# A change to a kernel

A Trainium2 kernel in raw Bass. Each change is traced through the code before it is run; then its result is given, and at the end why.

## The inputs

From the reference program:

~~~python
D_MODEL = 2048
BATCH = 1
SEQ = 256
DEPTH = 1
DEC_BATCH = 1
DEC_SEQ = 64
PAST_LEN = 128
CHUNK = 64
N_PAST_CHUNKS = 8
A_REACH = N_PAST_CHUNKS * CHUNK
HEAD_DIM = 128
H_A = 8
H_B = 8
W_A = H_A * HEAD_DIM
W_B = H_B * HEAD_DIM
REL_CLIP = 128
N_REL = 2 * REL_CLIP + 1
D_FF = 4 * D_MODEL
D_PLE = 256
Q_BLOCK = 128
RMS_EPS = 1e-6
D_IN = 3 * W_A + 3 * W_B + H_B + 2 * D_MODEL
SPLITS = [int(s) for s in np.cumsum([W_A, W_A, W_A, W_B, W_B, W_B, H_B, D_MODEL])]
SCALE = HEAD_DIM ** -0.5
NEG = -1e30
kernel_name = 'hybrid_chunkband_fox_stream_step'
_drawn_inputs = setup_inputs
def setup_inputs(seed: int = 0) -> dict:
    key = jax.random.key(seed)
    ks = jax.random.split(key, 32)
    f32 = jnp.float32
    la = min(A_REACH, PAST_LEN)
    def nrm(k, shape, scale=1.0):
        return jax.random.normal(k, shape, f32) * scale
    def gain(k, shape):
        return 1.0 + 0.05 * jax.random.normal(k, shape, f32)
    return {
        'x_prompt': nrm(ks[0], (BATCH, SEQ, D_MODEL)),
        'x_sample': nrm(ks[1], (DEC_BATCH, DEC_SEQ, D_MODEL)),
        'p_prompt': nrm(ks[2], (DEPTH, BATCH, SEQ, D_PLE)),
        'p_sample': nrm(ks[3], (DEPTH, DEC_BATCH, DEC_SEQ, D_PLE)),
        'cache_a_k': nrm(ks[4], (DEPTH, DEC_BATCH, la, H_A, HEAD_DIM)),
        'cache_a_v': nrm(ks[5], (DEPTH, DEC_BATCH, la, H_A, HEAD_DIM)),
        'cache_b_k': nrm(ks[6], (DEPTH, DEC_BATCH, PAST_LEN, H_B, HEAD_DIM)),
        'cache_b_v': nrm(ks[7], (DEPTH, DEC_BATCH, PAST_LEN, H_B, HEAD_DIM)),
        'cache_b_logf': jax.nn.log_sigmoid(3.0 + nrm(ks[8], (DEPTH, DEC_BATCH, PAST_LEN, H_B))),
        'g_mix': gain(ks[9], (DEPTH, D_MODEL)),
        'w_in': nrm(ks[10], (DEPTH, D_MODEL, D_IN), D_MODEL ** -0.5),
        'b_f': 3.0 + 0.5 * jax.random.normal(ks[11], (DEPTH, H_B), f32),
        'rel_bias': nrm(ks[12], (DEPTH, H_A, N_REL), 0.1),
        'w_a_proj': nrm(ks[13], (DEPTH, W_A, D_MODEL), W_A ** -0.5),
        'w_b_proj': nrm(ks[14], (DEPTH, W_B, D_MODEL), W_B ** -0.5),
        'w_o': nrm(ks[15], (DEPTH, D_MODEL, D_MODEL), D_MODEL ** -0.5),
        'g_mlp': gain(ks[16], (DEPTH, D_MODEL)),
        'w_up': nrm(ks[17], (DEPTH, D_MODEL, D_FF), D_MODEL ** -0.5),
        'w_down': nrm(ks[18], (DEPTH, D_FF, D_MODEL), D_FF ** -0.5),
        'g_ple': gain(ks[19], (DEPTH, D_MODEL)),
        'w_ple_gate': nrm(ks[20], (DEPTH, D_MODEL, D_MODEL), D_MODEL ** -0.5),
        'w_ple_proj': nrm(ks[21], (DEPTH, D_PLE, D_MODEL), D_PLE ** -0.5),
        'g_final': gain(ks[22], (D_MODEL,)),
    }
def setup_inputs(seed=0):
    import zlib
    import numpy as np
    out = dict(_drawn_inputs(seed))
    spreads = {}
    factors = {'cache_b_logf': 20.643, 'rel_bias': 7.67, 'g_ple': 22.38}
    for name, (base, spread) in spreads.items():
        noise = np.random.default_rng([zlib.crc32(name.encode()), seed]).standard_normal(out[name].shape)
        drawn = base * np.exp(spread * noise) if base else spread * noise
        out[name] = __import__('jax').numpy.asarray(drawn.astype(out[name].dtype))
    for name, factor in factors.items():
        out[name] = (out[name] * factor).astype(out[name].dtype)
    return out
~~~

## The kernel

This version passes the check below. Parts that the changes do not touch are left out, as marked.

~~~python
import numpy as np
import concourse.bass as bass
from concourse import mybir
F32 = mybir.dt.float32
F32R = mybir.dt.float32r
ALU = mybir.AluOpType
ACT = mybir.ActivationFunctionType
AX_X = mybir.AxisListType.X
P = 128
D_MODEL = 2048
HEADS = 8
HD = 128
PAST = 128
NEW = 64
SEQ = 256
TOK = NEW + SEQ
KEYS = PAST + TOK
KB = D_MODEL // P
D_FF = 4 * D_MODEL
QUARTERS = D_FF // D_MODEL
D_PLE = 256
CHUNK = 64
SLAB_KB = 8
SLAB = SLAB_KB * P
SLOTS = 4
EPS = 1e-6
SCALE = HD ** -0.5
NEG = -1e30
REL_CLIP = 128
BIAS_ROW = 384
S0, S1 = 0, PAST + NEW
P0, P1, P2 = S1, S1 + P, S1 + P + SEQ
UNITS = 2 * HEADS
T_UNIT = 0
T_MERGE = T_UNIT + 3 * UNITS
T_OUT = T_MERGE + 3 * KB
T_FF = T_OUT + KB
T_PLE = T_FF + QUARTERS * 2 * KB
T_GATE = T_PLE + 2
T_END = T_GATE + KB
MIX, MLP, PLE, FINAL = range(4)
HEAD = 3
HEAD_SLABS = [2 * t for t in range(HEAD)] + [2 * t + 1 for t in range(HEAD)]
HEAD_BANKS = (2, 3, 0)
X_CHUNKS = ((0, 1), (1, 1), (2, 2), (4, 4), (8, 4), (12, 4))
HALF_BLOCKS = SLAB_KB // 2
HALF_SLAB = SLAB // 2
WF_GROUPS = 4
WF_STEP = P // WF_GROUPS
LAST_TOK = TOK - 2 * P
Y_BLOCKS = 4
HALF_KB = KB // 2
Y_PIECES = ((0, 0), (0, 1), (1, 0), (1, 1), (2, 0), (2, 1), (0, 2), (0, 3), (1, 2), (1, 3))
Y_COLS = (0, D_MODEL, 2 * D_MODEL)
Y_BANKS = (0, 1, 6, 7, 4 + (T_GATE + KB - 1) % 2)
SUM_BANKS = (2, 3, 4 + T_GATE % 2)
class Panel:
    def __init__(self, first, stride=0, turn=0):
        self.first, self.stride, self.turn = first, stride, turn
        self.half = first % 2
    def plus(self, n):
        return Panel(self.first + n, self.stride, self.turn)
    def count(self, per=1, add=0):
        fixed = per * self.first + add
        return fixed + self.turn * (per * self.stride) if self.stride else fixed
    def loads(self):
        fixed = 16 * (self.first // 2 + 1)
        return fixed + self.turn * (8 * self.stride) if self.stride else fixed
class Unit:
    def __init__(self, head, mixer):
        self.head, self.mixer = head, mixer
    def count(self, per=1, add=0):
        return self.head * (2 * per) + (per * self.mixer + add)
def hybrid_layer(nc, io):
    from contextlib import ExitStack
    with ExitStack() as ctx:
        def sb(name, shape, dt=F32):
            return ctx.enter_context(nc.sbuf_tensor(name, shape, dt))
        def sem(name):
            return ctx.enter_context(nc.semaphore(name))
        def under(name, shape, dt=F32):
            guard = nc.sbuf_tensor(name, shape, dt)
            t = guard.__enter__()
            guard.__exit__(None, None, None)
            return t
# ... lines 86 to 102 left out
        rstd = sb("rstd", [P, TOK])
# ... lines 104 to 127 left out
        banks = ctx.enter_context(nc.psum_tensor("banks", [P, 8, 512], F32))
        SCORES, SAMPLE, VALUES, TURNED = 4, 5, 6, 7
        SUMS = VALUES
        GATE_BANK = 4
        FORGET = SAMPLE
        o_acc = banks[:, VALUES, 0:TOK]
        bias_rows = nc.dram_tensor("bias_rows", [HEADS, P, 2 * P], F32).ap()
        f_rows = nc.dram_tensor("f_rows", [HEADS, KEYS], F32).ap()
        def blk(t, n, count=1):
            return t[:, bass.ds(n * TOK, count * TOK)]
        def tm(n, count=1):
            return tmp[:, n * TOK:(n + count) * TOK]
        def squares(c):
            return ple_part[:, c * 4 * TOK:(c + 1) * 4 * TOK]
        def gain(which, n):
            return gains[:, bass.ds(n + which * KB, 1)]
        def f32(ap):
            return ap.bitcast(F32)
        LF_TOKENS = (0, P, TOK - P)
        def lf_col(n):
            return lf_cols[:, n * 3 * HEADS:(n + 1) * 3 * HEADS]
        def lf_turned():
            return banks[:, TURNED, 0:3 * HEADS]
        def lf_back():
            return banks[0:HEADS, TURNED, P:P + TOK]
# ... lines 153 to 187 left out
        s_row_rstd = sem("row_rstd_ready")
        s_turned_y = sem("piece_turned")
        s_scaled = [sem("piece_scaled_scalar"), sem("piece_scaled_vector")]
# ... lines 191 to 224 left out
        s_stored = sem("y_stored")
        s_idle = sem("idle_operand_cleared")
        s_pass = sem("wait_passed")
        def acc_count(t, add=1):
            return t.count(1, add - (2 if t.first >= T_GATE else 0))
        def token_half(t, half):
            return t[:, half * (TOK // 2):(half + 1) * (TOK // 2)]
        def tokens_of(t, rows, block=0):
            last = block * TOK + min(rows * P + P, TOK)
            return t[:, last - P:last]
        def y_piece(n, at_bank):
            rows, group = Y_PIECES[n]
            first = Y_COLS[rows] + group * Y_BLOCKS * P
            if at_bank:
                return banks[:, Y_BANKS[n % len(Y_BANKS)], 0:Y_BLOCKS * P]
            return y_rows[:, first:first + Y_BLOCKS * P]
        def by_engine(n, e):
            return (n + 1 - e) // 2
        def after(eng, s, value):
            if not isinstance(value, int) or value > 0:
                eng.wait_ge(s, value)
        def stand(eng, s, value):
            eng.wait_ge(s, value)
            eng.sem_inc(s_pass, 1)
        block = ctx.enter_context(nc.Block())
        @block.sync
        def _(sp):
            def load_x(c):
                first, blocks = X_CHUNKS[c]
                cols = slice(first * TOK, (first + blocks) * TOK)
                sp.dma_start(h[:, cols], io["x_t"][:, cols]).then_inc(s_x[c], 16)
            def load_slab(s, slot):
                sp.dma_start(w_raw[:, slot, :], s).then_inc(s_slab[slot], 16)
            w = io["w_slabs"]
            sp.dma_start(gains_h[:, 0:4 * KB + TOK], io["gains_x"]).then_inc(s_x[0], 16)
            load_x(1)
            sp.dma_start(w_raw[:, 1, 0:HALF_SLAB], w[1][:, 0:HALF_SLAB]).then_inc(s_half[1], 16)
            load_x(3)
            for s in range(HEAD):
                sp.dma_start(w_raw[:, s, HALF_SLAB:SLAB], w[s][:, HALF_SLAB:SLAB]).then_inc(s_slab[s], 16)
            load_x(4)
            load_slab(w[3], 3)
            load_x(5)
            bf = io["b_f"]
            sp.dma_start(b_f[:, :], bass.AP(tensor=bf.tensor, offset=0, ap=[[0, P], [1, HEADS]])).then_inc(s_forget, 16)
            sp.dma_start(logf[:, 0:PAST], io["logf_cache_t"]).then_inc(s_forget, 16)
            slabs = 2 * T_END
            first = SLOTS + (slabs - SLOTS) % SLOTS
            for s in range(SLOTS, first):
                sp.wait_ge(s_wlo, s - SLOTS + 1)
                load_slab(w[s], s % SLOTS)
            with sp.Fori(0, (slabs - first) // SLOTS) as i:
                for j in range(SLOTS):
                    s = first + j
                    split = sp.snap(i * SLOTS + (s - SLOTS + 1))
                    sp.wait_ge(s_wlo, split)
                    load_slab(w[bass.ds(i * SLOTS + s, 1)].rearrange("a p n -> (a p) n"), s % SLOTS)
            for pair in range(len(Y_PIECES) // 2):
                rows, group = Y_PIECES[2 * pair]
                cols = slice(group * Y_BLOCKS * P, (group + 2) * Y_BLOCKS * P)
                src = y_rows[:, Y_COLS[rows] + cols.start:Y_COLS[rows] + cols.stop]
                sp.wait_ge(s_scaled[0], pair + 1)
                sp.wait_ge(s_scaled[1], pair + 1)
                dst = io["y"][rows * P:rows * P + P, cols] if rows < 2 else io["y_last"]
                sp.dma_start(dst, src).then_inc(s_stored, 16)
            sp.wait_ge(s_stored, 16 * (len(Y_PIECES) // 2))
        @block.tensor
        def _(pe):
            def multiply(t, hi, lo, ready=None, value=None, bank_read=False, second=None, between=None, base=0):
                pe_bank = base + t.half
                if bank_read:
                    pe.wait_ge(s_acc, t.first - 1)
                for half in range(2):
                    if half and between:
                        between()
                    pe.wait_ge(s_wlo, t.count(2, half + 1))
                    slot = 2 * t.half + half
                    for kk in range(SLAB_KB):
                        k = half * SLAB_KB + kk
                        if k == KB - 1 and ready:
                            pe.wait_ge(ready, value)
                        bank = pe_bank if second is None or half == 0 else second
                        out = banks[:, bank, 0:TOK]
                        ws = slice(kk * P, (kk + 1) * P)
                        xs = slice(k * TOK, (k + 1) * TOK)
                        lo_k, hi_k = (0, KB - 1) if second is None else (half * SLAB_KB, half * SLAB_KB + SLAB_KB - 1)
                        nc.tensor.matmul(out, w_hi[:, slot, ws], hi[:, xs], start=k == lo_k, stop=False)
                        nc.tensor.matmul(out, w_hi[:, slot, ws], lo[:, xs], start=False, stop=False)
                        mm = nc.tensor.matmul(out, w_lo[:, slot, ws], hi[:, xs], start=False, stop=k == hi_k)
                    mm.then_inc(s_mul, 1)
            def token_sums(n, value):
                pe.wait_ge(s_ssq, value)
                nc.tensor.matmul(banks[:, SUMS, 0:TOK], ones[:, :], ssq[:, :], start=True, stop=True).then_inc(s_sum, 1)
            def scores(u):
                m = u.mixer
                q, k, v = q_t[m], k_t[m], v_t[m]
                pe.wait_ge(s_acc, u.count(3, T_UNIT + 3))
                pe.wait_ge(s_ld[m], u.head * 80 + 80)
                after(pe, s_logit, u.count(2))
                nc.tensor.matmul(banks[:, SCORES, 0:P], q[:, NEW:NEW + P], k[:, S1:S1 + P], start=True, stop=True)
                nc.tensor.matmul(banks[:, SCORES, P:P + SEQ], q[:, NEW + P:TOK], k[:, S1:KEYS], start=True, stop=True)
                nc.tensor.matmul(banks[:, SAMPLE, S0:S1], q[:, 0:P], k[:, 0:S1], start=True, stop=True).then_inc(s_score, 1)
            def turn(u):
                pe.wait_ge(s_prob, u.count(3, 2))
                after(pe, s_tcopy, u.count())
                b = banks[:, TURNED, 0:3 * P]
                nc.tensor.transpose(b[:, 0:P], probs[:, P0:P1], ident[:, :])
                nc.tensor.transpose(b[:, P:2 * P], probs[:, P1:P1 + P], ident[:, :])
                nc.tensor.transpose(b[:, 2 * P:3 * P], probs[:, P1 + P:P2], ident[:, :]).then_inc(s_turn, 1)
            def attend(u):
                pe.wait_ge(s_tcopy, u.count(1, 1))
                pe.wait_ge(s_sturned, u.count(1, 1))
                pe.wait_ge(s_vrows, u.count(1, 1))
                after(pe, s_olo, u.count())
                vc = v_cache[u.mixer]
                new, first, second = (v_rows[:, j * HD:(j + 1) * HD] for j in range(3))
                nc.tensor.matmul(o_acc[:, 0:NEW], vc[:, :], probs_t[:, 0:NEW], start=True, stop=False)
                nc.tensor.matmul(o_acc[:, 0:NEW], new, probs_t[:, NEW:P], start=False, stop=True)
                nc.tensor.matmul(o_acc[:, NEW:TOK], first, probs_t[:, P:3 * P], start=True, stop=False)
                nc.tensor.matmul(o_acc[:, NEW + P:TOK], second, probs_t[:, 3 * P:4 * P], start=False, stop=True).then_inc(s_pv, 1)
            def turn_forget():
                pe.wait_ge(s_facc, 2)
                for n, first in enumerate(LF_TOKENS):
                    out = lf_turned()[:, n * HEADS:(n + 1) * HEADS]
                    tr = nc.tensor.transpose(out, tm(0)[0:HEADS, first:first + P], ident[0:HEADS, 0:HEADS])
                tr.then_inc(s_fturn, 1)
            def turn_forget_back():
                pe.wait_ge(s_fdve, 12)
                for n, first in enumerate(LF_TOKENS):
                    tr = nc.tensor.transpose(lf_back()[:, first:first + P], lf_col(1)[:, n * HEADS:(n + 1) * HEADS], ident[:, :])
                tr.then_inc(s_fback, 1)
            def mix_in(t, between=None, bank_read=False):
                multiply(t, x_hi, x_lo, between=between, bank_read=bank_read)
            def unit(t, earlier, before, turned=None):
                mix_in(t)
                if earlier:
                    attend(earlier)
                scores(before)
                mix_in(t.plus(1))
                mix_in(t.plus(2), between=turned)
            def merge(t, first=False):
                multiply(t, o_hi, o_lo, s_olo if first else None, UNITS, second=2 + t.half)
            def head_step(t, k, slot):
                out = banks[:, HEAD_BANKS[t], 0:TOK]
                ws, xs = slice(k % SLAB_KB * P, (k % SLAB_KB + 1) * P), slice(k * TOK, (k + 1) * TOK)
                nc.tensor.matmul(out, w_hi[:, slot, ws], x_hi[:, xs], start=k == 0, stop=False)
                nc.tensor.matmul(out, w_hi[:, slot, ws], x_lo[:, xs], start=False, stop=False)
                return nc.tensor.matmul(out, w_lo[:, slot, ws], x_hi[:, xs], start=False, stop=k == KB - 1)
            def forget_parts():
                for first in range(0, KB, WF_GROUPS):
                    for g in range(WF_GROUPS):
                        k = first + g
                        out = banks[g * WF_STEP:g * WF_STEP + HEADS, FORGET, 0:TOK]
                        mm = nc.tensor.matmul(out, wf[:, k * HEADS:(k + 1) * HEADS], blk(h, k), start=first == 0, stop=first + WF_GROUPS == KB)
                mm.then_inc(s_fmul, 1)
# ... lines 380 to 425 left out
            def last_scores():
                attend(Unit(HEADS - 1, 0))
                scores(last)
# ... lines 429 to 441 left out
            with pe.Fori(0, KB // 2) as i:
                for j in range(2):
                    multiply(Panel(T_OUT + j, 2, i), m_hi, m_lo, None if j else s_mlo, KB)
            def up(t, first=False):
                multiply(t, x_hi, x_lo, s_xlo if first else None, 2 * KB)
            def down(t, quarter):
                multiply(t, o_hi, o_lo, None if t.half == (T_FF + 1) % 2 else s_olo, quarter * KB + 2 * KB)
# ... lines 449 to 465 left out
            for s in range(4):
# ... lines 467 to 478 left out
                        mm = nc.tensor.matmul(out, w_lo[:, slot, ws], m_hi[:, xs], start=False, stop=k == 1)
                mm.then_inc(s_mul, 1)
            def gate(t, between=None):
                multiply(t, x_hi, x_lo, between=between, base=GATE_BANK)
            pe.wait_ge(s_pread, 3)
            gate(Panel(T_GATE), between=lambda: token_sums(2, 1 + 2 * KB))
            gate(Panel(T_GATE + 1))
            with pe.Fori(1, KB // 2) as i:
                for j in range(2):
                    gate(Panel(T_GATE + j, 2, i))
            def turn_piece(n):
                rows, group = Y_PIECES[n]
                for j in range(Y_BLOCKS):
                    block = group * Y_BLOCKS + j
                    out = banks[:, Y_BANKS[n % len(Y_BANKS)], j * P:(j + 1) * P]
                    if rows < 2:
                        tr = nc.tensor.transpose(out, tokens_of(h, rows, block), ident[:, :])
                    else:
                        nc.tensor.transpose(out, tokens_of(h, rows, block + HALF_KB), ident[:, :])
                        tr = nc.tensor.transpose(out[0:LAST_TOK], tokens_of(h, rows, block)[:, P - LAST_TOK:P], ident[:, :])
                tr.then_inc(s_turned_y, 1)
            ready_pieces = len(Y_BANKS) - 1
            pe.wait_ge(s_ssq, 3 * KB)
            row_sums = [banks[:, bank, 0:1] for bank in SUM_BANKS]
            for rows, out in enumerate(row_sums):
                nc.tensor.matmul(out, tokens_of(ssq, rows), ones[:, 0:1], start=True, stop=False)
            pe.wait_ge(s_hg, KB - 1)
            for n in range(ready_pieces):
                turn_piece(n)
            def keep_busy(count):
                for n in range(count):
                    nc.tensor.transpose(banks[:, Y_BANKS[-1], 0:P], ident[:, :], ident[:, :])
            pe.wait_ge(s_gated[0], 2)
            for rows, out in enumerate(row_sums):
                if rows == 0:
                    pe.wait_ge(s_squared, 1)
                else:
                    pe.wait_ge(s_gated[3], 1)
                mm = nc.tensor.matmul(out, tokens_of(sq, rows), ones[:, 0:1], start=False, stop=True)
                if rows == 0:
                    keep_busy(2)
            mm.then_inc(s_sum, 1)
            for n in range(ready_pieces, len(Y_PIECES)):
                if n == len(Y_BANKS) - 1:
                    keep_busy(4)
                if n >= len(Y_BANKS):
                    done = n - len(Y_BANKS)
                    pe.wait_ge(s_scaled[done % 2], by_engine(done + 1, done % 2))
                if Y_PIECES[n] in ((0, 3), (1, 3), (2, 1)):
                    pe.wait_ge(s_last_hg, 1)
                turn_piece(n)
        @block.scalar
        def _(act):
            def split_weights(t, halves=(0, 1)):
                for half in halves:
                    slot = 2 * t.half + half
                    act.wait_ge(s_slab[slot], t.loads())
                    after(act, s_mul, t.count(2, half - SLOTS + 1))
                    nc.scalar.activation(w_hi[:, slot, :], w_raw[:, slot, :], ACT.Copy).then_inc(s_whi, 1)
            def split_slab(s):
                act.wait_ge(s_slab[s % SLOTS], 16 * (s // SLOTS + 1))
                after(act, s_mul, s - SLOTS + 1)
                nc.scalar.activation(w_hi[:, s % SLOTS, :], w_raw[:, s % SLOTS, :], ACT.Copy).then_inc(s_whi, 1)
            def root(n):
                act.wait_ge(s_sum, n)
                nc.scalar.activation(mean[:, :], banks[:, SUMS, 0:TOK], ACT.Sqrt, bias=eps[:, :], scale=1.0 / D_MODEL).then_inc(s_root, 1)
            def ready_root():
                nc.scalar.activation(unused[:, :], ones[:, 0:1], ACT.Sqrt)
            def load_unit(u):
# ... lines 548 to 551 left out
                def head(t):
                    return t[bass.ds(i, 1)].rearrange("a p n -> (a p) n")
# ... lines 554 to 558 left out
                else:
                    after(act, s_bias[1], i * 3)
                    act.dma_start(f_keys[:, :], f_rows[bass.ds(i, 1), :].broadcast_to([P, KEYS])).then_inc(s_ld[1], 16)
                    act.dma_start(f_query[:, 1:3], bass.AP(tensor=f_rows.tensor, offset=i * KEYS + S1,
                                                           ap=[[1, P], [P, 2]]),
                                  allow_slow_non_contiguous=True).then_inc(s_ld[1], 16)
                    act.dma_start(f_query[0:NEW, 0:1], bass.AP(tensor=f_rows.tensor, offset=i * KEYS + PAST,
                                                               ap=[[1, NEW], [1, 1]]),
                                  allow_slow_non_contiguous=True).then_inc(s_ld[1], 16)
                act.dma_start(k_t[m][:, 0:PAST], head(io["k_cache_t"][m])).then_inc(s_ld[m], 16)
                act.dma_start(v_cache[m][:, :], head(io["v_cache"][m])).then_inc(s_ld[m], 16)
            def store_kv(u):
                m, i = u.mixer, u.head
                act.wait_ge(s_acc, u.count(3, T_UNIT + 3))
                for j, src in ((0, k_t[m][:, PAST:KEYS]), (1, v_t[m][:, NEW:NEW + TOK])):
                    out = io["kv_t"][2 * m + j][bass.ds(i, 1)].rearrange("a p n -> (a p) n")
                    act.dma_start(out, src).then_inc(s_kv[m], 16)
            def exps(u):
                after(act, s_inv, u.count())
                for n, (rows, c, a, b) in enumerate(((P, 1, P0, P1), (P, 2, P1, P2), (NEW, 0, S0, S1))):
                    act.wait_ge(s_max, u.count(3, n + 1))
                    nc.scalar.activation(probs[0:rows, a:b], probs[0:rows, a:b], ACT.Exp, bias=neg_max[0:rows, c:c + 1],
                                         accum_out=exp_sum[0:rows, c:c + 1]).then_inc(s_exp, 1)
            def copy_turned(u, number):
                act.wait_ge(s_turn, number)
                after(act, s_pv, u.count())
                nc.scalar.activation(probs_t[:, P:4 * P], banks[:, TURNED, 0:3 * P], ACT.Copy).then_inc(s_tcopy, 1)
            def split_output(u):
                stand(act, s_pv, u.count(1, 1))
                nc.scalar.activation(blk(o_hi, u.head + HEADS * u.mixer), o_acc, ACT.Copy).then_inc(s_ohi, 1)
            act.dma_start(w_raw[:, 0, 0:HALF_SLAB], io["w_slabs"][0][:, 0:HALF_SLAB]).then_inc(s_half[0], 16)
            first, blocks = X_CHUNKS[2]
            cols = slice(first * TOK, (first + blocks) * TOK)
            act.dma_start(h[:, cols], io["x_t"][:, cols]).then_inc(s_x[2], 16)
            act.dma_start(w_raw[:, 2, 0:HALF_SLAB], io["w_slabs"][2][:, 0:HALF_SLAB]).then_inc(s_half[2], 16)
            act.dma_start(wf_raw[:, :], io["w_forget"]).then_inc(s_wf, 16)
            act.wait_ge(s_const, 3)
            ready_root()
            def split_x(c):
                first, blocks = X_CHUNKS[c]
                act.wait_ge(s_x[c], 16)
                for n in range(first, first + blocks):
                    nc.scalar.activation(blk(x_hi, n), blk(h, n), ACT.Copy, scale=gain(MIX, n)).then_inc(s_xhi, 1)
            def split_first_half(s):
                act.wait_ge(s_half[s], 16)
                nc.scalar.activation(w_hi[:, s, 0:HALF_SLAB], w_raw[:, s, 0:HALF_SLAB], ACT.Copy).then_inc(s_half_hi, 1)
# ... lines 605 to 617 left out
            def square(c):
                nc.scalar.activation(squares(c), blk(h, 4 * c, 4), ACT.Square).then_inc(s_sqa, 1)
# ... lines 620 to 655 left out
            def unit(t, earlier, before, this, whole=False):
                split_weights(t.plus(2))
                split_output(earlier)
                store_kv(before)
                exps(before)
                load_unit(this)
                split_weights(t.plus(3))
                split_weights(t.plus(4), (0,))
                if whole:
                    copy_turned(before, 2)
                split_weights(t.plus(4), (1,))
# ... lines 667 to 674 left out
            def sigmoid(t, src, dst):
                act.wait_ge(s_acc, acc_count(t))
                nc.scalar.activation(tm(dst), tm(src), ACT.Sigmoid).then_inc(s_gate, 1)
            def merged(n):
                stand(act, s_merged, n + 1)
                nc.scalar.activation(blk(m_hi, n), tm(4), ACT.Copy).then_inc(s_mhi, 1)
            def merge(t, n):
                split_weights(t.plus(2))
                sigmoid(t, 0, 1)
                split_weights(t.plus(3))
                sigmoid(t.plus(1), 2, 3)
                split_weights(t.plus(4))
                merged(n)
# ... lines 688 to 711 left out
            def residual(t, n, which):
                stand(act, s_acc, acc_count(t))
                nc.scalar.activation(blk(x_hi, n), blk(h, n), ACT.Copy, scale=gain(which, n)).then_inc(s_xhi, 1)
            with act.Fori(0, KB // 2) as i:
                for j in range(2):
# ... lines 717 to 719 left out
            def hidden(t, number, n):
                split_weights(t.plus(2))
                stand(act, s_sqr, number + 1)
                nc.scalar.activation(blk(o_hi, n), tm(1), ACT.Copy).then_inc(s_ohi, 1)
            act.wait_ge(s_mul, 2 * T_FF)
            act.wait_ge(s_xlo, 2 * KB)
            act.dma_start(tm(4, 2), io["p_t"]).then_inc(s_p, 16)
            ready_root()
            split_weights(Panel(T_FF + 2))
            root(2)
            act.wait_ge(s_sqr, 1)
            nc.scalar.activation(blk(o_hi, 0), tm(1), ACT.Copy).then_inc(s_ohi, 1)
            act.wait_ge(s_p, 16)
            nc.scalar.activation(m_hi[:, 0:2 * TOK], tm(4, 2), ACT.Copy).then_inc(s_mhi, 1)
            hidden(Panel(T_FF + 1), 1, 1)
            with act.Fori(1, KB // 2) as i:
# ... lines 736 to 756 left out
            for s in range(4):
                act.wait_ge(s_mul, 2 * T_PLE + s + 1)
                g = 4 * (1 - s % 2)
                nc.scalar.activation(ple_part[:, s * 4 * TOK:(s + 1) * 4 * TOK].rearrange("p (n t) -> p n t", n=4),
                                     banks[:, g:g + 4, 0:TOK], ACT.Copy).then_inc(s_pread, 1)
                split_weights(Panel(T_PLE + 2 + s // 2), (s % 2,))
            root(3)
            def gate(t, n, ahead):
                if ahead:
                    split_weights(t.plus(2))
                sigmoid(t, 0, 1)
                stand(act, s_sq, n + (2 * KB + 1))
                nc.scalar.activation(blk(h, n), blk(h, n), ACT.Copy, scale=gain(FINAL, n)).then_inc(s_hg, 1)
            with act.Fori(0, KB // 2 - 1) as i:
                for j in range(2):
                    gate(Panel(T_GATE + j, 2, i), i * 2 + j, True)
            gate(Panel(T_GATE + KB - 2), KB - 2, False)
            for part in range(2):
                act.wait_ge(s_gated[0], part + 1)
                nc.scalar.activation(token_half(tm(1), part), token_half(tm(0), part), ACT.Sigmoid).then_inc(s_gated[1], 1)
            ready_root()
            act.wait_ge(s_sum, 4)
            sums = banks[:, SUM_BANKS[0]:SUM_BANKS[-1] + 1, 0:1].rearrange("p b n -> p (b n)")
            nc.scalar.activation(mean[:, 0:len(SUM_BANKS)], sums, ACT.Sqrt, bias=eps[:, :], scale=1.0 / D_MODEL).then_inc(s_row_root, 1)
            for n in range(0, len(Y_PIECES), 2):
                rows = Y_PIECES[n][0]
                act.wait_ge(s_row_rstd, 1 + rows // 2)
                act.wait_ge(s_turned_y, n + 1)
                nc.scalar.activation(y_piece(n, False), y_piece(n, True), ACT.Copy, scale=rstd[:, rows:rows + 1]).then_inc(s_scaled[0], 1)
            act.wait_ge(s_out, 16 * 3)
        @block.vector
        def _(dve):
            def split_weights(t, halves=(0, 1)):
                for half in halves:
                    slot = 2 * t.half + half
                    dve.wait_ge(s_whi, t.count(2, half + 1))
                    nc.vector.tensor_tensor(w_lo[:, slot, :], w_raw[:, slot, :], f32(w_hi[:, slot, :]), ALU.subtract).then_inc(s_wlo, 1)
            def summed(t, base=0):
                dve.wait_ge(s_mul, t.count(2, 2))
                return banks[:, base + t.half, 0:TOK]
            def inverse_rms(n):
                dve.wait_ge(s_root, n)
                nc.vector.reciprocal(rstd[:, :], mean[:, :]).then_inc(s_rstd, 1)
                dve.wait_ge(s_rstd, n)
            def split_input(n, which, number):
                dve.wait_ge(s_xhi, number + 1)
                nc.vector.scalar_tensor_tensor(out=blk(x_lo, n), in0=blk(h, n), scalar=gain(which, n), in1=f32(blk(x_hi, n)),
                                               op0=ALU.mult, op1=ALU.subtract).then_inc(s_xlo, 1)
            def evacuate(t, u, what, acc=None):
                acc = summed(t) if acc is None else acc
                m = u.mixer
                after(dve, s_score, u.count(1, -1))
                if what == 0:
                    nc.vector.scalar_tensor_tensor(out=q_t[m][:, :], in0=acc, scalar=SCALE, in1=rstd[:, :],
                                                   op0=ALU.mult, op1=ALU.mult).then_inc(s_acc, 1)
                    return
                after(dve, s_kv[m], u.head * 32)
                out = k_t[m][:, PAST:KEYS] if what == 1 else v_t[m][:, NEW:NEW + TOK]
                nc.vector.tensor_tensor(out, acc, rstd[:, :], ALU.mult).then_inc(s_acc, 1)
            def logits(u):
                m = u.mixer
                dve.wait_ge(s_score, u.count(1, 1))
                dve.wait_ge(s_bias[m], u.head * (2 + m) + (2 + m))
                after(dve, s_tcopy, u.count())
                after(dve, s_sturned, u.count())
                nc.vector.tensor_tensor(probs[:, P0:P2], banks[:, SCORES, 0:P2 - P0], bias[m][:, P0:P2], ALU.add).then_inc(s_logit, 1)
                nc.vector.tensor_tensor(probs[0:NEW, S0:S1], banks[0:NEW, SAMPLE, S0:S1], bias[m][0:NEW, S0:S1], ALU.add).then_inc(s_logit, 1)
                for n, (rows, c, a, b) in enumerate(((P, 1, P0, P1), (P, 2, P1, P2), (NEW, 0, S0, S1))):
                    if n != 1:
                        dve.wait_ge(s_logit, u.count(2, 1 + (n == 2)))
                    nc.vector.tensor_reduce(neg_max[0:rows, c:c + 1], probs[0:rows, a:b], AX_X, ALU.max, negate=True).then_inc(s_max, 1)
            def invert(u):
                dve.wait_ge(s_exp, u.count(3, 3))
                after(dve, s_prob, u.count(3))
                nc.vector.reciprocal(inv_sum[:, :], exp_sum[:, :]).then_inc(s_inv, 1)
            def split_output(u):
                dve.wait_ge(s_ohi, u.count(1, 1))
                n = u.head + HEADS * u.mixer
                nc.vector.tensor_tensor(blk(o_lo, n), o_acc, f32(blk(o_hi, n)), ALU.subtract).then_inc(s_olo, 1)
            def by_block(t, first, count, stride, at):
                return t[:, first:first + count * stride].rearrange("p (n c) -> p n c", n=count)[:, :, at:at + 32]
            def turn_values(u, rows=range(4)):
                if 0 in rows:
                    after(dve, s_pv, u.count())
                    dve.wait_ge(s_acc, u.count(3, T_UNIT + 3))
                for i in rows:
                    for j in range(4):
                        src = by_block(v_t[u.mixer][32 * i:32 * i + 32], 0, 3, P, 32 * j)
                        tr = nc.vector.transpose(by_block(v_rows[32 * j:32 * j + 32], 0, 3, P, 32 * i), src)
                if 3 in rows:
                    tr.then_inc(s_vrows, 1)
            def turn_prompt(u):
                dve.wait_ge(s_prob, u.count(3, 2))
                after(dve, s_pv, u.count())
                for i in range(4):
                    for j in range(4):
                        src = by_block(probs[32 * i:32 * i + 32], P0, 3, P, 32 * j)
                        tr = nc.vector.transpose(by_block(probs_t[32 * j:32 * j + 32], P, 3, P, 32 * i), src)
                tr.then_inc(s_tcopy, 1)
            def turn_sample(u):
                dve.wait_ge(s_prob, u.count(3, 3))
                after(dve, s_pv, u.count())
                for i in range(NEW // 32):
                    for j in range(4):
                        src = by_block(probs[32 * i:32 * i + 32, 32 * j:32 * j + P], 0, 2, NEW, 0)
                        tr = nc.vector.transpose(by_block(probs_t[32 * j:32 * j + 32], 0, 2, NEW, 32 * i), src)
                tr.then_inc(s_sturned, 1)
            def split_slab(s):
                dve.wait_ge(s_whi, s + 1)
                nc.vector.tensor_tensor(w_lo[:, s % SLOTS, :], w_raw[:, s % SLOTS, :], f32(w_hi[:, s % SLOTS, :]), ALU.subtract).then_inc(s_wlo, 1)
# ... lines 867 to 869 left out
            def split_x(c):
                first, blocks = X_CHUNKS[c]
                for n in range(first, first + blocks):
                    split_input(n, MIX, n)
            def split_first_half(s):
                dve.wait_ge(s_half_hi, s + 1)
                nc.vector.tensor_tensor(w_lo[:, s, 0:HALF_SLAB], w_raw[:, s, 0:HALF_SLAB], f32(w_hi[:, s, 0:HALF_SLAB]),
                                        ALU.subtract).then_inc(s_half_lo, 1)
# ... lines 878 to 909 left out
            def head_sum(t):
                dve.wait_ge(s_mul, HEAD + t + 1)
                return banks[:, HEAD_BANKS[t], 0:TOK]
# ... lines 913 to 926 left out
            def step(ins, n):
                ins.then_inc(s_fdve, 1)
                dve.wait_ge(s_fdve, n)
            split_weights(Panel(4), (1,))
            lf = [lf_col(n) for n in range(6)]
            def heads(t):
                return t.rearrange("p (n h) -> p n h", h=HEADS)
# ... lines 934 to 991 left out
            def gate_logits(t, dst, base=0):
                nc.vector.tensor_tensor(tm(dst), summed(t, base), rstd[:, :], ALU.mult).then_inc(s_acc, 1)
            def merge(t, n):
                acc = summed(t)
                dve.wait_ge(s_gate, n * 2 + 2)
                nc.vector.tensor_tensor(tm(4), acc, tm(1), ALU.mult).then_inc(s_branch, 1)
                nc.vector.tensor_tensor(tm(5), banks[:, 2 + t.half, 0:TOK], tm(3), ALU.mult).then_inc(s_acc, 1)
                dve.wait_ge(s_branch, n + 1)
                dve.wait_ge(s_acc, acc_count(t))
                nc.vector.tensor_tensor(tm(4), tm(4), tm(5), ALU.add).then_inc(s_merged, 1)
                dve.wait_ge(s_mhi, n + 1)
                nc.vector.tensor_tensor(blk(m_lo, n), tm(4), f32(blk(m_hi, n)), ALU.subtract).then_inc(s_mlo, 1)
            def merge_all(t, n):
                gate_logits(t, 0)
                split_weights(t.plus(2))
                gate_logits(t.plus(1), 2)
                split_weights(t.plus(3))
                merge(t.plus(2), n)
                split_weights(t.plus(4))
# ... lines 1011 to 1030 left out
            def add_to_h(t, n):
                nc.vector.tensor_tensor(blk(h, n), summed(t), blk(h, n), ALU.add).then_inc(s_acc, 1)
# ... lines 1033 to 1039 left out
            def hidden(t, number, n):
                acc = summed(t)
                nc.vector.scalar_tensor_tensor(out=tm(0), in0=acc, scalar=0.0, in1=rstd[:, :],
                                               op0=ALU.max, op1=ALU.mult).then_inc(s_acc, 1)
                dve.wait_ge(s_ohi, number + (UNITS + 1))
                nc.vector.tensor_tensor(blk(o_lo, n), tm(1), f32(blk(o_hi, n)), ALU.subtract).then_inc(s_olo, 1)
# ... lines 1046 to 1088 left out
            def gate(t, n, ahead):
                gate_logits(t, 0, GATE_BANK)
                if ahead:
                    split_weights(t.plus(2))
                dve.wait_ge(s_gate, n + (2 * KB + 1))
                nc.vector.tensor_tensor(tm(2), tm(1), blk(ple_part, n), ALU.mult).then_inc(s_plep, 1)
                dve.wait_ge(s_plep, n + 1)
                nc.vector.tensor_tensor(blk(h, n), blk(h, n), tm(2), ALU.add).then_inc(s_hfin, 1)
# ... lines 1097 to 1100 left out
            gate(Panel(T_GATE + KB - 2), KB - 2, False)
            acc = summed(Panel(T_GATE + KB - 1), GATE_BANK)
            n = KB - 1
            for part in range(2):
                nc.vector.tensor_tensor(token_half(tm(0), part), token_half(acc, part), token_half(rstd, part), ALU.mult).then_inc(s_gated[0], 1)
            for part in range(2):
                dve.wait_ge(s_gated[1], part + 1)
                nc.vector.tensor_tensor(token_half(tm(2), part), token_half(tm(1), part), token_half(blk(ple_part, n), part), ALU.mult).then_inc(s_gated[2], 1)
                dve.wait_ge(s_gated[2], part + 1)
                nc.vector.tensor_tensor(token_half(blk(h, n), part), token_half(blk(h, n), part), token_half(tm(2), part), ALU.add).then_inc(s_plep, 1)
            dve.wait_ge(s_plep, KB + 1)
            dve.wait_ge(s_ssq, 3 * KB)
            nc.vector.tensor_tensor(token_half(sq, 1), token_half(blk(h, n), 1), token_half(blk(h, n), 1), ALU.mult).then_inc(s_gated[3], 1)
            dve.wait_ge(s_row_root, 1)
            nc.vector.reciprocal(rstd[:, 0:len(SUM_BANKS)], mean[:, 0:len(SUM_BANKS)]).then_inc(s_row_rstd, 1)
            for n in range(1, len(Y_PIECES), 2):
                rows = Y_PIECES[n][0]
                if n == 3:
                    nc.vector.reciprocal(rstd[0:LAST_TOK, 2:3], mean[LAST_TOK:P, 2:3]).then_inc(s_row_rstd, 1)
                dve.wait_ge(s_row_rstd, 1 + rows // 2)
                dve.wait_ge(s_turned_y, n + 1)
                nc.vector.tensor_scalar(y_piece(n, False), y_piece(n, True), rstd[:, rows:rows + 1], None, ALU.mult).then_inc(s_scaled[1], 1)
        @block.gpsimd
        def _(pool):
            nc.gpsimd.memset(ident[:, :], 0.0).then_inc(s_const, 1)
            nc.gpsimd.memset(ones[:, :], 1.0).then_inc(s_const, 1)
            pool.wait_ge(s_const, 1)
            nc.gpsimd.affine_select(out=ident[:, :], in_=ident[:, :], compare_op=ALU.not_equal, fill=1.0, base=0,
                                    pattern=[[-1, P]], channel_multiplier=1).then_inc(s_const, 1)
            def make_bias(u):
                m, i = u.mixer, u.head
                b = bias[m]
                stand(pool, s_ld[m], i * 80 + 80)
# ... lines 1134 to 1138 left out
                for rows, c, a, e, key, base in parts:
                    nc.gpsimd.tensor_scalar(b[0:rows, a:e], f_keys[0:rows, key:key + e - a], -1.0, f_query[0:rows, c:c + 1],
                                            ALU.mult, ALU.add).then_inc(s_decay, 1)
                stand(pool, s_decay, i * 3 + 3)
                for rows, c, a, e, key, base in parts:
                    nc.gpsimd.affine_select(out=b[0:rows, a:e], in_=b[0:rows, a:e], compare_op=ALU.is_ge, fill=NEG, base=base,
                                            pattern=[[-1, e - a]], channel_multiplier=1).then_inc(s_bias[1], 1)
            def normalise(u):
                stand(pool, s_inv, u.count(1, 1))
                for rows, c, a, e in ((P, 1, P0, P1), (P, 2, P1, P2), (NEW, 0, S0, S1)):
                    nc.gpsimd.tensor_scalar(probs[0:rows, a:e], probs[0:rows, a:e], inv_sum[0:rows, c:c + 1], None, ALU.mult).then_inc(s_prob, 1)
            pool.wait_ge(s_fcopy, WF_GROUPS - 1)
            parts = [tm(2 + g)[0:HEADS] for g in range(1, WF_GROUPS)]
# ... lines 1152 to 1162 left out
            normalise(Unit(HEADS - 1, 1))
            def add_squares(done, ready, value, blocks=KB):
                pool.wait_ge(s_sum, done + 1)
                nc.gpsimd.memset(ssq[:, :], 0.0).then_inc(s_sqp, 1)
                pool.wait_ge(s_sqp, cleared[done])
                with pool.Fori(0, blocks) as n:
                    stand(pool, s_ssq, n + (done * KB + 1))
                    stand(pool, ready, n + value)
                    nc.gpsimd.tensor_tensor(sq[:, :], blk(h, n), blk(h, n), ALU.mult).then_inc(s_sq, 1)
                    pool.wait_ge(s_sq, n + (done * KB + 1))
                    nc.gpsimd.tensor_tensor(ssq[:, :], ssq[:, :], sq[:, :], ALU.add).then_inc(s_ssq, 1)
            cleared = {done: 1 + done for done in range(3)}
            add_squares(0, s_acc, T_OUT + 1)
            with pool.Fori(0, QUARTERS) as quarter:
                with pool.Fori(0, KB) as n:
                    pool.wait_ge(s_acc, quarter * (2 * KB) + n + (T_FF + 1))
                    nc.gpsimd.tensor_tensor(tm(1), tm(0), tm(0), ALU.mult).then_inc(s_sqr, 1)
            add_squares(1, s_acc, T_PLE - KB + 1)
            add_squares(2, s_hfin, 1, KB - 1)
            last = blk(h, KB - 1)
            pool.wait_ge(s_ssq, 3 * KB)
            pool.wait_ge(s_plep, KB)
            nc.gpsimd.tensor_tensor(token_half(sq, 0), token_half(last, 0), token_half(last, 0), ALU.mult).then_inc(s_squared, 1)
            pool.wait_ge(s_squared, 1)
            pool.wait_ge(s_gated[3], 1)
            nc.gpsimd.tensor_scalar(last, last, gain(FINAL, KB - 1), None, ALU.mult).then_inc(s_last_hg, 1)
def slabs_of(w):
    rows, cols = w.shape
    s = w.reshape(rows // SLAB, SLAB_KB, P, cols // P, P).transpose(3, 0, 2, 1, 4)
    return s.reshape(cols // P, rows // SLAB, P, SLAB)
def kernel(**inputs):
# ... lines 1194 to 1200 left out
    def put(first, panels):
        slabs[2 * first:2 * first + 2 * len(panels)] = panels.reshape(-1, P, SLAB)
# ... lines 1203 to 1218 left out
    def by_block(sample, prompt):
        t = np.concatenate([sample.reshape(NEW, -1), prompt.reshape(SEQ, -1)], 0)
        return np.ascontiguousarray(t.T.reshape(-1, P, TOK).transpose(1, 0, 2).reshape(P, -1))
# ... lines 1222 to 1247 left out
    io = {n: nc.dram_tensor("in_" + n, v.shape, F32, kind="ExternalInput").ap() for n, v in arrays.items()}
    io |= {n: nc.dram_tensor("out_" + n, s, F32, kind="ExternalOutput").ap() for n, s in outputs.items()}
# ... lines 1250 to 1256 left out
    def prompt(t):
        return np.ascontiguousarray(t[NEW:])[None, None]
    def sample(t):
        return np.ascontiguousarray(t[0:NEW])[None, None]
    def band(j):
        return np.concatenate([rolled[j], kv[j][0:NEW]], 0)[None, None]
# ... lines 1263 to 1266 left out
~~~

## The check

Each version is built for the chip and then run in the instruction-level simulator with its race detector on. The run must end, and the outputs must be finite and agree with the reference within bounds. A version can fail by a data race, a semaphore race, a deadlock, NaN or inf, wrong values, a read of memory that it has not written, or a refusal by the build. The simulator fills memory that was never written with NaN and refuses most reads of bytes that still belong to an earlier tile.

## Change 1, to the kernel above

~~~diff
--- before.py
+++ after.py
@@ -47,6 +47,7 @@
 HALF_SLAB = SLAB // 2
 WF_GROUPS = 4
 WF_STEP = P // WF_GROUPS
+SHARED = 2
 LAST_TOK = TOK - 2 * P
 Y_BLOCKS = 4
 HALF_KB = KB // 2
@@ -238,8 +239,11 @@
             if at_bank:
                 return banks[:, Y_BANKS[n % len(Y_BANKS)], 0:Y_BLOCKS * P]
             return y_rows[:, first:first + Y_BLOCKS * P]
-        def by_engine(n, e):
-            return (n + 1 - e) // 2
+        def scaled(n, e):
+            return n if n <= SHARED else SHARED + (n - SHARED + 1 - e) // 2
+        def shared_part(n, e, at_bank):
+            half = Y_BLOCKS * P // 2
+            return banks[:, Y_BANKS[e], n * half:(n + 1) * half] if at_bank else y_piece(n, False)[:, e * half:(e + 1) * half]
         def after(eng, s, value):
             if not isinstance(value, int) or value > 0:
                 eng.wait_ge(s, value)
@@ -279,15 +283,21 @@
                     split = sp.snap(i * SLOTS + (s - SLOTS + 1))
                     sp.wait_ge(s_wlo, split)
                     load_slab(w[bass.ds(i * SLOTS + s, 1)].rearrange("a p n -> (a p) n"), s % SLOTS)
-            for pair in range(len(Y_PIECES) // 2):
-                rows, group = Y_PIECES[2 * pair]
+            for n in range(SHARED):
+                rows, group = Y_PIECES[n]
+                cols = slice(group * Y_BLOCKS * P, (group + 1) * Y_BLOCKS * P)
+                sp.wait_ge(s_scaled[0], scaled(n + 1, 0))
+                sp.wait_ge(s_scaled[1], scaled(n + 1, 1))
+                sp.dma_start(io["y"][rows * P:rows * P + P, cols], y_piece(n, False)).then_inc(s_stored, 16)
+            for n in range(SHARED, len(Y_PIECES), 2):
+                rows, group = Y_PIECES[n]
                 cols = slice(group * Y_BLOCKS * P, (group + 2) * Y_BLOCKS * P)
                 src = y_rows[:, Y_COLS[rows] + cols.start:Y_COLS[rows] + cols.stop]
-                sp.wait_ge(s_scaled[0], pair + 1)
-                sp.wait_ge(s_scaled[1], pair + 1)
+                sp.wait_ge(s_scaled[0], scaled(n + 2, 0))
+                sp.wait_ge(s_scaled[1], scaled(n + 2, 1))
                 dst = io["y"][rows * P:rows * P + P, cols] if rows < 2 else io["y_last"]
                 sp.dma_start(dst, src).then_inc(s_stored, 16)
-            sp.wait_ge(s_stored, 16 * (len(Y_PIECES) // 2))
+            sp.wait_ge(s_stored, 16 * (SHARED + (len(Y_PIECES) - SHARED) // 2))
         @block.tensor
         def _(pe):
             def multiply(t, hi, lo, ready=None, value=None, bank_read=False, second=None, between=None, base=0):
@@ -491,6 +501,9 @@
                 for j in range(Y_BLOCKS):
                     block = group * Y_BLOCKS + j
                     out = banks[:, Y_BANKS[n % len(Y_BANKS)], j * P:(j + 1) * P]
+                    if n < SHARED:
+                        e, half = j * 2 // Y_BLOCKS, Y_BLOCKS // 2
+                        out = banks[:, Y_BANKS[e], (n * half + j % half) * P:(n * half + j % half + 1) * P]
                     if rows < 2:
                         tr = nc.tensor.transpose(out, tokens_of(h, rows, block), ident[:, :])
                     else:
@@ -523,7 +536,7 @@
                     keep_busy(4)
                 if n >= len(Y_BANKS):
                     done = n - len(Y_BANKS)
-                    pe.wait_ge(s_scaled[done % 2], by_engine(done + 1, done % 2))
+                    pe.wait_ge(s_scaled[done % 2], scaled(max(done + 1, SHARED), done % 2))
                 if Y_PIECES[n] in ((0, 3), (1, 3), (2, 1)):
                     pe.wait_ge(s_last_hg, 1)
                 turn_piece(n)
@@ -778,7 +791,12 @@
             act.wait_ge(s_sum, 4)
             sums = banks[:, SUM_BANKS[0]:SUM_BANKS[-1] + 1, 0:1].rearrange("p b n -> p (b n)")
             nc.scalar.activation(mean[:, 0:len(SUM_BANKS)], sums, ACT.Sqrt, bias=eps[:, :], scale=1.0 / D_MODEL).then_inc(s_row_root, 1)
-            for n in range(0, len(Y_PIECES), 2):
+            for n in range(SHARED):
+                rows = Y_PIECES[n][0]
+                act.wait_ge(s_row_rstd, 1)
+                act.wait_ge(s_turned_y, n + 1)
+                nc.scalar.activation(shared_part(n, 0, False), shared_part(n, 0, True), ACT.Copy, scale=rstd[:, rows:rows + 1]).then_inc(s_scaled[0], 1)
+            for n in range(SHARED, len(Y_PIECES), 2):
                 rows = Y_PIECES[n][0]
                 act.wait_ge(s_row_rstd, 1 + rows // 2)
                 act.wait_ge(s_turned_y, n + 1)
@@ -1113,9 +1131,14 @@
             nc.vector.tensor_tensor(token_half(sq, 1), token_half(blk(h, n), 1), token_half(blk(h, n), 1), ALU.mult).then_inc(s_gated[3], 1)
             dve.wait_ge(s_row_root, 1)
             nc.vector.reciprocal(rstd[:, 0:len(SUM_BANKS)], mean[:, 0:len(SUM_BANKS)]).then_inc(s_row_rstd, 1)
-            for n in range(1, len(Y_PIECES), 2):
+            for n in range(SHARED):
                 rows = Y_PIECES[n][0]
-                if n == 3:
+                dve.wait_ge(s_row_rstd, 1)
+                dve.wait_ge(s_turned_y, n + 1)
+                nc.vector.tensor_scalar(shared_part(n, 1, False), shared_part(n, 1, True), rstd[:, rows:rows + 1], None, ALU.mult).then_inc(s_scaled[1], 1)
+            for n in range(SHARED + 1, len(Y_PIECES), 2):
+                rows = Y_PIECES[n][0]
+                if n == SHARED + 1:
                     nc.vector.reciprocal(rstd[0:LAST_TOK, 2:3], mean[LAST_TOK:P, 2:3]).then_inc(s_row_rstd, 1)
                 dve.wait_ge(s_row_rstd, 1 + rows // 2)
                 dve.wait_ge(s_turned_y, n + 1)
~~~

### Trace

1. The diff in order.
 - `SHARED = 2` is a new module constant.
 - `by_engine` goes; `scaled(n, e)` and `shared_part(n, e, at_bank)` come. They touch `Y_BANKS[0..1]` and `y_rows`.
 - SP: the first pair store becomes two single-piece stores, then pair stores from n=2; the final `s_stored` target changes.
 - PE `turn_piece`: pieces 0 and 1 get other bank addresses.
 - PE reuse wait: now `scaled(max(done + 1, SHARED), done % 2)`.
 - ACT: pieces 0 and 1 in halves, then n=2,4,6,8.
 - DVE: pieces 0 and 1 in halves, then n=3,5,7,9; the `rstd` column 2 reciprocal is keyed to `n == SHARED + 1`.

2. Constants. T_MERGE=48, T_OUT=96, T_FF=112, T_PLE=240, T_GATE=242. So `Y_BANKS` = (0,1,6,7,5) and `SUM_BANKS` = (2,3,4). `Y_PIECES[0]` and `[1]` are (0,0) and (0,1): both rows 0, columns 0:512 and 512:1024.

3. Do the writer's and readers' bank addresses agree? For n<2, `e = j * 2 // Y_BLOCKS` gives 0,0,1,1 for j=0..3, and half is 2 blocks. Piece 0 puts blocks 0,1 in bank 0 columns 0:256 and blocks 2,3 in bank 1 columns 0:256. Piece 1 starts at (1*2+0)*128=256: blocks 4,5 in bank 0 columns 256:512, blocks 6,7 in bank 1 columns 256:512. `shared_part(n, e, True)` has half=256 and reads bank e, n*256:(n+1)*256. These are the same ranges. Each instruction stays inside one 2 KiB bank.

4. Is the destination right? `y_piece(n, False)[:, e*256:(e+1)*256]` places e=0 in the first two blocks and e=1 in the last two. For piece 1, ACT writes `y_rows` 512:768 and DVE 768:1024. Together with piece 0 the four writes tile 0:1024 without overlap. Slicing an AP again is a form the kernel already uses in `tokens_of(...)[:, P - LAST_TOK:P]`.

5. Bank collision between two readers? ACT reads only bank 0 for the shared pieces and DVE only bank 1. The Trainium skill's PSUM page says two engines on one bank and quadrant collide even when both read, and here the halves are split by bank, so that does not arise.

6. Can PE still be writing piece 1 in bank 0 while ACT reads piece 0 there? `act.wait_ge(s_turned_y, n + 1)` is only 1 for n=0, so that wait does not cover piece 1. ACT, however, first passed `act.wait_ge(s_sum, 4)`. The fourth `s_sum` increment is on the last row-sum matmul, which PE issues after `for n in range(ready_pieces): turn_piece(n)` has turned pieces 0..3. The Trainium skill's tensor engine page says matmuls start and complete in program order, and a PE transpose is one of them. DVE passes `s_row_root`, which ACT increments after that same wait. Both readers are therefore after all writes of pieces 0..3, and the question is answered by `s_sum`.

7. Were banks 0 and 1 free at the first turning? Piece 0 now touches bank 1 as well as bank 0. Before either, PE waits `s_ssq >= 48` and `s_hg >= 15`. ACT increments `s_hg` after its four `s_pread` copies, the last reader of banks 0..3 (s=3, g=0). The gate panels use banks 4 and 5. The open row-sum groups are in 2, 3 and 4, so no transpose disturbs their written bits.

8. Counts by hand. ACT increments `s_scaled[0]` for pieces 0,1,2,4,6,8: values 1..6. DVE increments `s_scaled[1]` for 0,1,3,5,7,9: values 1..6.
 - n=5, done=0, bank 0: waits `s_scaled[0] >= scaled(2,0)=2`. ACT, the sole reader of bank 0, has read both halves.
 - n=6, done=1, bank 1: `s_scaled[1] >= 2`; DVE has read both.
 - n=7, done=2, bank 6: `scaled(3,0)=2+2//2=3`, ACT's piece 2.
 - n=8, done=3, bank 7: `scaled(4,1)=2+2//2=3`, DVE's piece 3.
 - n=9, done=4, bank 5: `scaled(5,0)=2+4//2=4`, ACT's piece 4.
 Without `max`, n=5 would have accepted 1 while piece 1 was still unread in bank 0; the `max` supplies the 2.

9. SP stores. n=0 waits 1 and 1, the two halves of piece 0, and stores columns 0:512. n=1 waits 2 and 2 and stores 512:1024. n=2: `scaled(4,0)=2+3//2=3`, `scaled(4,1)=3`. n=4: `2+5//2=4` and `2+4//2=4`, to `y_last` from `y_rows` 4096:5120. n=6: 5 and 5. n=8: `2+9//2=6` and `2+8//2=6`. That covers all ten pieces. Six DMAs give 96, and the final wait is 16*(2+4)=96. Only the full total is waited on, so mixed completions do no harm.

10. Could there be a cycle? PE turns piece 4 without a reuse wait. ACT pieces 0,1,2 need `s_turned_y` up to 3 and DVE pieces 0,1,3 up to 4, all already given. PE piece 5 then needs ACT 2 and `s_last_hg`, which pool gives after `s_squared` and `s_gated[3]`; neither depends on the shared pieces. ACT piece 4 needs `s_row_rstd >= 2` and turn 5. DVE gives the former just before piece 3, whose own wait is only 1. DVE piece 5 needs turn 6, then PE 7, 8, 9 follow in turn. Nothing waits backwards.

11. Scalars. Both shared pieces use `rstd[:, 0:1]`; both engines wait `s_row_rstd >= 1`, DVE included, so the same-engine read of a fresh reciprocal is fenced. The second reciprocal writes `rstd[0:64, 2:3]`, a column no shared read touches. `n == SHARED + 1` is 3, as before.

12. Writers of `y_rows` have swapped over some columns: ACT now writes 512:768 and DVE 256:512. Its declaration is left out, so an overlay is possible. Whatever ACT, DVE or PE did there earlier is ordered: ACT is behind DVE through `s_row_rstd`, DVE behind ACT through `s_row_root`, both behind PE through `s_sum`. Pool's possibly overlapping late work is on `last`, which PE reads afterwards in `turn_piece`.

13. Legality and names. The DVE `tensor_scalar` has one PSUM input, ACT a plain scaled copy, and both write fp32 SBUF. The printed code has no remaining use of `by_engine`; left-out lines cannot be checked. `half` inside `turn_piece` is local to it.

14. Weighing: no fault was met. The riskiest new access is ACT's read of bank 0 columns 0:256 beside PE's piece 1 writes in the same bank, closed by `act.wait_ge(s_sum, 4)`; next is the bank 0 reuse by piece 5, closed by `scaled(max(done + 1, SHARED), ...)`=2. The forecast is that the version passes.

Verdict before the run: it passes the check (chance of passing: 95 in 100).

### Result

The version passed the check. It also gave the right result on a Trainium2 chip.

## Why change 1 passed

A near version failed with a data race:

~~~text
PsumBankConflict: PSUM bank conflict (core 0): DVE READ(banks) and the earlier Activation READ(banks) both use PSUM bank 0, partitions 0-31, and nothing orders them: the earlier instruction is Activation instruction #923 and engine DVE is only synchronized with Activation instructions through #922.
Prior Instruction I-4583 : ACT Activation wait:S[piece_turned]>=1 out=[dt.float32@y_rows_set:[[5120, 128], [1, 256]]] in=[dt.float32@banks_set:[[4096, 128], [1, 256]], 0, dt.float32@rstd_set:[[320, 128], [1, 1]], 0] func=ActivationFunctionType.Copy  update:S[piece_scaled_scalar]++1
[cut]
~~~

From that version to this one:

~~~diff
--- before.py
+++ after.py
@@ -244,5 +244,5 @@
         def shared_part(n, e, at_bank):
             half = Y_BLOCKS * P // 2
-            return y_piece(n, at_bank)[:, e * half:(e + 1) * half]
+            return banks[:, Y_BANKS[e], n * half:(n + 1) * half] if at_bank else y_piece(n, False)[:, e * half:(e + 1) * half]
         def after(eng, s, value):
             if not isinstance(value, int) or value > 0:
@@ -502,4 +502,7 @@
                     block = group * Y_BLOCKS + j
                     out = banks[:, Y_BANKS[n % len(Y_BANKS)], j * P:(j + 1) * P]
+                    if n < SHARED:
+                        e, half = j * 2 // Y_BLOCKS, Y_BLOCKS // 2
+                        out = banks[:, Y_BANKS[e], (n * half + j % half) * P:(n * half + j % half + 1) * P]
                     if rows < 2:
                         tr = nc.tensor.transpose(out, tokens_of(h, rows, block), ident[:, :])
@@ -534,7 +537,5 @@
                 if n >= len(Y_BANKS):
                     done = n - len(Y_BANKS)
-                    if done < SHARED:
-                        pe.wait_ge(s_scaled[1 - done % 2], scaled(done + 1, 1 - done % 2))
-                    pe.wait_ge(s_scaled[done % 2], scaled(done + 1, done % 2))
+                    pe.wait_ge(s_scaled[done % 2], scaled(max(done + 1, SHARED), done % 2))
                 if Y_PIECES[n] in ((0, 3), (1, 3), (2, 1)):
                     pe.wait_ge(s_last_hg, 1)
~~~

The change sets ScalarE and VectorE to scale the two halves of one piece at the same time, both from PSUM. The easiest break is that both read one bank. The rule comes from the Trainium skill's PSUM page and from the message: two engines must not touch one bank and quadrant together, reads against reads included, even at disjoint columns.

This version splits each shared piece by bank. `return banks[:, Y_BANKS[e], n * half:(n + 1) * half] if at_bank else ...` gives ScalarE (e=0) bank 0 and VectorE (e=1) bank 1. In `turn_piece`, `e, half = j * 2 // Y_BLOCKS, Y_BLOCKS // 2` puts blocks j=0,1 in bank 0 and j=2,3 in bank 1, at the same columns.

The near version returned `y_piece(n, at_bank)[:, e * half:(e + 1) * half]`, so both halves of piece 0 lay in bank 0. The message shows the ScalarE read waiting on `piece_turned` >= 1, 256 columns wide, and a DVE read of bank 0 that nothing orders with it. The DVE instruction is not printed; likely it is the e=1 half of piece 0.

Each bank now holds parts of both pieces for one reader, so reuse needs that reader's second part: `scaled(max(done + 1, SHARED), done % 2)` is 2 for pieces 5 and 6.

The trace in hindsight. The forecast was right. Step 5 decided it: ScalarE reads only bank 0 and VectorE only bank 1, which is exactly what the near version lacked. Steps 3, 8 and 9 carry the rest, and their ranges and counts recount correctly, the value 2 for pieces 5 and 6 and the final 96 included. Step 14 ranked ScalarE's read beside the transposes of piece 1 first; that is closed by `act.wait_ge(s_sum, 4)`, while the near run failed at the place of step 5. Step 12 rested on the left-out declaration of `y_rows`; the pass settles in the simulator that the new writers race with nothing there. Step 13 left open other uses of `by_engine`; the build that ran settles that.

To carry over. When work on a PSUM tile is divided between ScalarE and VectorE and nothing orders the two, check that the halves lie in different banks or quadrants, since disjoint columns of one bank and quadrant still conflict even for two reads. If each bank then serves one reader for several pieces, check that the wait before reusing it counts that reader's last part.
